# A change to a kernel

A Trainium2 kernel in raw Bass. Each change is traced through the code before it is run; then its result is given, and at the end why.

## The inputs

From the reference program:

~~~python
D_MODEL = 1024
BATCH = 1
SEQ = 256
DEPTH = 1
DEC_BATCH = 8
DEC_SEQ = 1
PAST_LEN = 256
PAGE_SIZE = 128
H_A = 4
DK_A = 128
DV_A = 128
W_A = H_A * DV_A
HGRN_CHUNK = 64
H_B = 4
DK_B = 64
DV_B = 2 * DK_B
QK_B = H_B * 2 * DK_B
W_B = H_B * DV_B
Q_BLOCK = 128
NEG_INF = -1e30
N_EXPERTS = 32
TOP_K = 4
D_FF = D_MODEL
SWIGLU_LIMIT = 7.0
SWIGLU_ALPHA = 1.702
MOE_BLOCK = 128
EPS = 1e-6
IN_SPLITS = (W_A, 2 * W_A, 3 * W_A, 4 * W_A, 4 * W_A + QK_B, 4 * W_A + 2 * QK_B,
             4 * W_A + 2 * QK_B + W_B, 4 * W_A + 2 * QK_B + W_B + D_MODEL)
D_IN = 4 * W_A + 2 * QK_B + W_B + 2 * D_MODEL
kernel_name = 'hgrn2_diffattn_moe_decoder_step'
~~~

The reference program's inputs, by name, type and shape:

~~~text
x_prompt: float32 [1, 256, 1024]
x_sample: float32 [8, 1, 1024]
cache_k: float32 [1, 20, 128, 4, 128]
cache_v: float32 [1, 20, 128, 4, 128]
state_hgrn: float32 [1, 8, 4, 128, 128]
page_table: int32 [8, 2]
c_prompt: float32 [1, 1024]
c_sample: float32 [8, 1024]
w_mod: float32 [1, 1024, 6144]
b_mod: float32 [1, 6144]
g_pre_mix: float32 [1, 1024]
g_post_mix: float32 [1, 1024]
g_pre_ffn: float32 [1, 1024]
g_post_ffn: float32 [1, 1024]
w_in: float32 [1, 1024, 5632]
hgrn_lb: float32 [2, 512]
g_hgrn: float32 [1, 4, 128]
lam_q1: float32 [1, 64]
lam_k1: float32 [1, 64]
lam_q2: float32 [1, 64]
lam_k2: float32 [1, 64]
g_subln: float32 [1, 128]
w_proj_a: float32 [1, 512, 1024]
w_proj_b: float32 [1, 512, 1024]
w_out: float32 [1, 1024, 1024]
w_router: float32 [1, 1024, 32]
b_router: float32 [1, 32]
w_gate_up: float32 [1, 32, 1024, 2048]
b_gate_up: float32 [1, 32, 2048]
w_down: float32 [1, 32, 1024, 1024]
b_down: float32 [1, 32, 1024]
~~~

## The kernel

This version passes the check below. Parts that the changes do not touch are left out, as marked.

~~~python
import math
from contextlib import ExitStack
import numpy as np
import concourse.bass as bass
from concourse import mybir
F32 = mybir.dt.float32
BF16 = mybir.dt.bfloat16
I32 = mybir.dt.int32
U32 = mybir.dt.uint32
ALU = mybir.AluOpType
ACT = mybir.ActivationFunctionType
AX = mybir.AxisListType.X
P = 128
D = 1024
# ... lines 15 to 18 left out
NCH = 3
# ... lines 20 to 27 left out
E = 32
TOPK = 4
M = 32
MAXB = E + T * TOPK // M + 1
# ... lines 32 to 38 left out
UNIT = 4096
NSLOT = 10
NU = 6
NLOAD = E * NU
LAST_ROWS = [(0, 2), (2, 3), (3, 4)]
D_IN = 5632
CONST_WIDTHS = [("ident", 128), ("onehot_e", E), ("ones", 128), ("tri", 128), ("iota_slot", M), ("iota_e", E),
# ... lines 46 to 53 left out
def constants():
# ... lines 55 to 59 left out
    put("ident", np.eye(P))
# ... lines 61 to 83 left out
    put("onehot_e", (p[:, None] % E == np.arange(E)[None, :]).astype(np.float32))
# ... lines 85 to 110 left out
AUX = {n: i for i, n in enumerate(AUX_ORDER)}
# ... lines 112 to 114 left out
def build(nc, a, o):
    ctx = ExitStack()
    with ctx:
# ... lines 118 to 120 left out
        def S(name):
            if name not in sems:
                sems[name] = ctx.enter_context(nc.semaphore(name))
            return sems[name]
# ... lines 125 to 168 left out
        PB = [ctx.enter_context(nc.psum_tensor(f"PB{i}", [P, 512], F32)) for i in range(8)]
        def C(name, rows=P):
            at, w = CONST[name]
            return cst[0:rows, at:at + w]
        ident = C("ident")
# ... lines 174 to 223 left out
        wrA = C("scan")[:, 0:KC * E].rearrange("p (k e) -> p k e", k=KC)
# ... lines 225 to 239 left out
        for n, w in (("ssq", 3), ("rs", 3), ("lb", 12), ("omlb", 4), ("lam", 8), ("egl", 16), ("nm", 16),
                     ("l", 16), ("r", 16), ("snm", 1), ("sl", 1), ("sr", 1), ("top", 24), ("idx", 24),
                     ("idf", 24), ("ge", 12), ("gs", 3), ("gr", 3), ("g", 12), ("grel", 12),
                     ("nb", 32), ("incl", 32), ("cmp", 32), ("first", NCH), ("y2", 6), ("vaT", 32), ("vbT", 32),
# ... lines 244 to 247 left out
        def sv(n, lo=0, hi=None, rows=P, r0=0):
            s, w = sm[n]
            return small[r0:rows, s + lo:s + (w if hi is None else hi)]
        mo = {}
# ... lines 252 to 256 left out
        mo["y_part"] = cst[:, CONST["scan"][0] - 64:CONST["scan"][0] + 448]
        mo["eq"] = attf[:, 0:NCH * TOPK * M]
        mo["Pm"] = attf[:, 384:384 + NCH * M]
        mo["PgT"] = attf[:, 480:480 + T]
        b_down = [gpre[:, :], gpost[:, :]]
        gate_T = C("tri")[:, 0:NCH * E]
# ... lines 263 to 275 left out
        ffn_scale = [(0, 768, attf), (768, D, C("sbias")[:, 0:256])]
# ... lines 277 to 286 left out
        def own_cols_of(rows, j):
            return rows.rearrange("t (u g w) -> t g u w", u=4, g=4)[:, j]
        def x1_of(c):
            return x1_last if c == 1 else wide[:, 2 * D:3 * D]
        x1r = big[:, 3 * UNIT:3 * UNIT + 256]
        g2r = big[:, 4 * UNIT:4 * UNIT + 2 * D].rearrange("p (s d) -> p s d", s=2)
        outr = big[:, 5 * UNIT:5 * UNIT + NCH * D].rearrange("p (c d) -> p c d", c=NCH)
        out_sq = big[:, 2 * UNIT:2 * UNIT + 512]
        acc_of = {(0, 0): PB[0], (0, 1): PB[1], (1, 0): PB[2], (1, 1): PB[3]}
        GU = PB[4]
        DN, MISC, ACC2 = (PB[5 + ((AUX["rt1"] + 2) + i) % 3] for i in range(3))
        def acc(c, half):
            return acc_of[c, half][:, :]
# ... lines 300 to 328 left out
        def _(sp):
            wmod = a["w_mod"][0].rearrange("(k p) n -> p k n", p=P)
            win = a["w_in"][0].rearrange("(k p) n -> p k n", p=P)
            def load_unit(n):
                e, u = n // NU, n % NU
# ... lines 334 to 402 left out
            for n in range(NSLOT, NLOAD):
                e, u = (n - NSLOT) // NU, (n - NSLOT) % NU
                if n == NSLOT or u == 0:
                    before = sp.value_load(used_tab[0:1, e:e + 1], min_val=0, max_val=NU * MAXB)
                sp.wait_ge(S("w_used"), before + (u + 1))
                if n < NLOAD - 1:
                    load_unit(n)
                else:
                    src = a["w_down"][0, E - 1, 4 * P:8 * P, :].rearrange("(p r) n -> p (r n)", r=4)
                    for i, (r0, r1) in enumerate(LAST_ROWS):
                        cols = slice(r0 * D, r1 * D)
                        sp.dma_start(unit_slot(n)[:, cols], src[:, cols]).then_inc(S(f"piece{i}_landed"), 16)
            before = sp.value_load(used_tab[0:1, E - 2:E - 1], min_val=0, max_val=NU * MAXB)
            sp.wait_ge(S("w_used"), before + NU)
            sp.dma_start(g2r[:, 0, :], bass.AP(g_rows.tensor, 9 * D, [[0, P], [1, D]])).then_inc(S("g2_loaded"), 16)
            for j in range(4):
                cols = slice(j * 256, (j + 1) * 256)
                sp.dma_start(x1r[32 * j:32 * j + NS, :], x_spill[:, cols]).then_inc(S("x1_back"), 16)
                sp.dma_start(g2r[32 * j:32 * j + NS, 1, 0:256], g_rows[1, 1:9, cols]).then_inc(S("g2_loaded"), 16)
            for j in range(2):
                sp.wait_ge(S("final_ready"), 3)
                sp.dma_start(o[1][:, 0, j * 256:(j + 1) * 256], outr[32 * j:32 * j + NS, 2, 0:256]
# ... lines 425 to 427 left out
        def _(pool):
# ... lines 429 to 496 left out
            pool.tensor_copy(tri_h, C("tri")).then_inc(S("sel_ready"), 1)
            pool.tensor_copy(ones_h, C("ones")).then_inc(S("sel_ready"), 1)
            pool.wait_ge(S("rows_stored"), 144)
            pool.dma_start(G[:, 0, :], bass.AP(g_rows.tensor, 0, [[0, P], [1, D]])).then_inc(S("g1_loaded"), 16)
            for c in range(2):
                pool.dma_start(x1_of(c), a["x_prompt"][0, c * P:(c + 1) * P, :]).then_inc(S("g1_loaded"), 16)
# ... lines 503 to 525 left out
            pool.tensor_copy(sel[:, :], C("onehot_e", 96)).then_inc(S("sel_ready"), 1)
# ... lines 527 to 534 left out
        def _(pe):
# ... lines 536 to 545 left out
            def tr(out, in_, n=P):
                return pe.transpose(out, in_, ident[0:n, 0:n])
# ... lines 548 to 554 left out
            def first_bias(bank, kind):
                pe.wait_ge(S("bmod_loaded"), 16)
                for j in range(4):
                    pe.matmul(bank[32 * j:32 * j + 32, 0:256], ident[0:4, j:j + 1].to_broadcast([4, 32]),
                              mod[0:4, 0, kind * 256:(kind + 1) * 256], start=True, stop=False,
                              tile_position=(0, 32 * j))
# ... lines 561 to 598 left out
            def first_unit_cols():
                bank = begin("b4")
                pe.wait_ge(S("r4_ready"), 1)
                for j in range(4):
                    mm = pe.matmul(bank[:, 9 * j:9 * j + 9], r4_rows[:, j * P:(j + 1) * P], C("onehot_e")[:, 0:9],
# ... lines 604 to 718 left out
            def value_rows(name):
# ... lines 720 to 722 left out
                full(pe.matmul(bank[0:NS, :], C("selt"), tok[:, :], start=True, stop=True))
            def sample_rows(name):
                bank = begin(name)
                pe.wait_ge(S("proj_free" if name == "vas" else "kk_ready"), PROJ["vas"] + 1 if name == "vas" else 1)
                for h in range(H):
                    out = bank[32 * h:32 * h + NS, 0:P]
                    if name == "vas":
                        mm = pe.matmul(out, C("selt"), tok[:, h * P:(h + 1) * P], start=True, stop=True,
                                       tile_position=(0, 32 * h))
                    else:
                        mm = pe.matmul(out, KK[:, h, TP:T], ident, start=True, stop=True, tile_position=(0, 32 * h))
                full(mm)
            def value_cols(name):
                bank = begin(name)
                for h in range(H):
                    mm = pe.matmul(bank[:, h * NS:(h + 1) * NS], tok[:, h * P:(h + 1) * P], C("selt"),
                                   start=True, stop=True)
                full(mm)
            def outer(pair, b):
# ... lines 742 to 744 left out
                for i in range(2):
                    r = 32 * (2 * pair + i)
                    full(pe.matmul(banks[i][:, :], tok[r:r + NS, 0:P], vm[r:r + NS, 4 * b:4 * b + 4, :],
                                   start=True, stop=True, tile_position=(r, 0)))
# ... lines 749 to 776 left out
            def sample_scores():
# ... lines 778 to 783 left out
                full(pe.matmul(bank[0:64, PAST:PAST + 1], self_lhs, C("ones")[:, 0:1], start=True, stop=True))
# ... lines 785 to 801 left out
            def sample_outputs():
                bank = begin("sv")
                pe.wait_ge(S("vals_ready"), 1)
                for h in range(H):
                    mm = pe.matmul(bank[:, h * NS:(h + 1) * NS], vals[:, h * P:(h + 1) * P],
                                   C("onehot_e")[:, h:E:H], start=True, stop=True)
                full(mm)
            def state_outputs():
                bank = begin("so")
                pe.wait_ge(S("vals_ready"), 2)
                for h in range(H):
                    mm = pe.matmul(bank[:, h * NS:(h + 1) * NS], vals[:, h * P:(h + 1) * P],
                                   C("onehot_e")[:, 0:NS], start=True, stop=True)
                full(mm)
            def head_sums(branch, sq):
                for i in range(3):
                    bank = begin(f"n{branch}{i}")
                    pe.wait_ge(S(f"sq{branch}_ready"), 1)
                    full(pe.matmul(bank[:, 0:352], C("ones"), sq[:, i * 352:(i + 1) * 352], start=True, stop=True))
# ... lines 821 to 829 left out
            def logit_consts():
                bank = begin("lc")
                pe.wait_ge(S("samples_act"), 1)
                full(pe.matmul(bank[:, 0:E], C("onehot_e")[:, 0:1].to_broadcast([P, P]), sv("lcon", E, 2 * E),
# ... lines 834 to 849 left out
            in_tok(6, [(rows_from, "qs", QT, slice(TP, T), NS)],
                   [(rows_from, "tok0", KT_, slice(0, P), P)],
                   [(rows_from, "tok1", KT_, slice(P, 2 * P), P)],
                   [(rows_from, "toks", KT_, slice(TP, T), NS)],
# ... lines 854 to 907 left out
            def group_sum(name, sums, step):
                bank = begin(name)
                pe.wait_ge(S("samples_act"), step)
                for j in range(4):
                    mm = pe.matmul(bank[32 * j:32 * j + 32, 0:1], C("onehot_e"), sums, start=True, stop=True)
# ... lines 913 to 929 left out
            def x1_T(c, *names):
                for i, name in enumerate(names):
                    bank = begin(name)
                    pe.wait_ge(S("x1_half"), 2 * c + i + 1)
                    for q in range(4):
                        k = 4 * i + q
                        mm = tr(bank[:, q * P:(q + 1) * P], x1_of(c)[:, k * P:(k + 1) * P])
# ... lines 937 to 945 left out
            def logits(c):
                bank = begin(f"rt{c}")
                pe.wait_ge(S(f"x1T{c}_copied"), 3)
                full(pe.matmul(bank[:, 0:E], lparts[:, c, :], C("onehot_e"), start=True, stop=True))
            def zero(bank, n):
                pe.matmul(bank[:, 0:n], zeros[:, :], biases[:, 0:n], start=True, stop=False)
            def add_zeros(n):
                for _ in range(n):
                    pe.matmul(acc(0, 0), zeros[:, :], biases[:, 0:512], start=False, stop=False)
            out_samples()
            out_rows(0, 0, 0, 2)
            group_sum("sm0", sv("y2", 4, 5), 2)
# ... lines 958 to 973 left out
            for half in range(2):
                zero(acc(0, half), 512)
            add_zeros(3)
            cols = [GU[:, c * E:(c + 1) * E] for c in range(NCH)]
            sums = DN[:, 0:E]
            pe.wait_ge(S("sel_ready"), 2)
            pe.wait_ge(S("mask_ready"), 2)
            for j in range(4):
                pe.matmul(cols[2][32 * j:32 * j + 32, :], tri_h[0:32, 0:32], mask_h[0:32, 2, :],
                          start=True, stop=True, tile_position=(0, 32 * j))
            for c in range(2):
                pe.matmul(cols[c], ones_h[0:32, :], mask_h[0:32, 2, :], start=True, stop=False, tile_position=(0, 0))
# ... lines 986 to 991 left out
            for half in range(2):
                zero(acc(1, half), 512)
            logits(1)
            pe.matmul(sums, ones_h[0:32, :], mask_h[0:32, 2, :], start=True, stop=False, tile_position=(0, 0))
# ... lines 996 to 1000 left out
            def down_biases():
                pe.wait_ge(S("bdown_loaded"), 16 * 8)
                pe.wait_ge(S("gate_T_ready"), 1)
                for c in range(2):
                    for half in range(2):
                        for j in range(4):
                            rows = slice(32 * j, 32 * j + 32)
                            pe.matmul(acc(c, half)[rows, :], gate_T[rows, c * E:(c + 1) * E], b_down[half][rows, :],
                                      start=False, stop=False, tile_position=(32 * j, 32 * j))
                for j in range(4):
                    rows = slice(32 * j, 32 * j + 32)
                    pe.matmul(ACC2[32 * j:32 * j + NS, 0:256], gate_T[rows, 3 * E - NS:3 * E],
                              b_down[j // 2][rows, (j % 2) * 256:(j % 2 + 1) * 256],
                              start=False, stop=False, tile_position=(32 * j, 32 * j))
            def groups(row):
                return row.rearrange("p (t u h j c) -> p t j h u c", t=2, u=2, h=2, j=2)
            def gather():
# ... lines 1018 to 1022 left out
                for j in range(4):
                    rows = slice(32 * j, 32 * j + 32)
                    by_row = sh2[rows, :].rearrange("t (u i r) -> t u r i", u=4, r=2)
                    mm = pe.matmul(MISC[rows, 0:256], mo["Pm"][rows, 2 * M:3 * M], by_row, start=False, stop=True,
                                   tile_position=(32 * j, 32 * j))
                mm.then_inc(S("gathered"), 1)
            def scatter_prompt(last, chunks=(0, 1)):
                for c in chunks:
                    for half in range(2):
                        rows = slice(64 * half + 32 * c, 64 * half + 32 * c + 32)
                        mm = pe.matmul(acc(c, half), mo["PgT"][rows, c * P:(c + 1) * P], mo["y"][rows, :],
                                       start=False, stop=last, tile_position=(64 * half + 32 * c, 0))
                return mm
            def scatter_samples(last):
                for j in range(4):
                    rows = slice(32 * j, 32 * j + 32)
                    mm = pe.matmul(ACC2[32 * j:32 * j + NS, 0:256], mo["PgT"][rows, TP:T],
                                   mo["y"][rows, (j % 2) * 256:(j % 2 + 1) * 256], start=False, stop=last,
                                   tile_position=(32 * j, 32 * j))
                mm.then_inc(S("scattered"), 1)
            def gates_T():
                for c in range(2):
                    for j in range(4):
                        pe.matmul(GU[32 * j:32 * j + 32, c * P:(c + 1) * P], mo["Pg"][:, c * M:(c + 1) * M],
                                  ident, start=True, stop=True, tile_position=(0, 32 * j))
                for j in range(4):
                    mm = pe.matmul(GU[32 * j:32 * j + 32, TP:T], mo["Pg"][0:32, 2 * M:3 * M], C("selt", 32),
                                   start=True, stop=True, tile_position=(0, 32 * j))
                mm.then_inc(S("gates_turned"), 1)
            def gate_up(e, b):
                    pe.wait_ge(S("xT_ready"), b + 1)
                    pe.wait_ge(S("pgT_ready"), b + 1)
                    for j in range(4):
                        pe.matmul(GU[32 * j:32 * j + 32, :], sel[:, e:e + 1].to_broadcast([96, M]), groups(biases[:, :])[:, j // 2, j % 2],
                                  start=True, stop=False)
                    for u in range(4):
                        pe.wait_ge(*unit_landed(e * NU + u))
                        w = unit_slot(e * NU + u)
                        for r in range(2):
                            for j in range(4):
                                mm = pe.matmul(GU[32 * j:32 * j + 32, :], mo["xT"][:, (2 * u + r) * M:(2 * u + r + 1) * M],
                                               groups(w[:, r * 2 * D:(r + 1) * 2 * D])[:, j // 2, j % 2],
                                               start=False, stop=(u == 3 and r == 1))
                        mm.then_inc(S("w_used"), 1)
            def rest(e, b):
                    pe.wait_ge(S("P_ready"), b + 2)
                    pe.wait_ge(S("y_ready"), b + 1)
# ... lines 1070 to 1074 left out
                    pe.wait_ge(S("sig_ready"), b + 1)
                    gates_T()
                    pe.wait_ge(S("actT_ready"), b + 1)
                    for u in range(2):
                        in_pieces = e * NU + 4 + u == NLOAD - 1
                        if not in_pieces:
                            pe.wait_ge(*unit_landed(e * NU + 4 + u))
                        w = unit_slot(e * NU + 4 + u)
                        for r in range(4):
                            if in_pieces:
                                for i, (r0, _r1) in enumerate(LAST_ROWS):
                                    if r == r0:
                                        pe.wait_ge(S(f"piece{i}_landed"), 16 * (len(UNITS[i::4]) + 1))
                            for half in range(2):
                                j = 2 * half + r % 2
                                mm = pe.matmul(DN[32 * j:32 * j + 32, :], mo["actT"][:, (4 * u + r) * M:(4 * u + r + 1) * M],
                                               w[:, r * D + half * 512:r * D + (half + 1) * 512],
                                               start=(u == 0 and r < 2), stop=(u == 1 and r >= 2))
                        mm.then_inc(S("w_used"), 1)
            add_zeros(2)
            pe.wait_ge(S("P_ready"), 1)
            pe.wait_ge(S("h2_ready"), NCH)
            gather()
            pe.wait_ge(S("aux_free"), AUX["rt1"] + 1)
            zero(ACC2, 256)
            pe.wait_ge(S("sel_ready"), 3)
            blocks_of_first = pe.alloc_register("blocks_of_first")
            pe.reg_mov(blocks_of_first, 1)
            pe.wait_ge(S("samples_act"), 7)
            for e in range(E):
                if e == 2:
                    down_biases()
                if e == 0:
                    with pe.Fori(0, blocks_of_first) as b:
                        gate_up(e, b)
                        pe.wait_ge(S("tab_ready"), 1)
                        pe.reg_load(blocks_of_first, tab[0:1, 1:2])
                        rest(e, b)
                    continue
                first = pe.value_load(tab[0:1, e:e + 1], min_val=0, max_val=MAXB)
                last = pe.value_load(tab[0:1, e + 1:e + 2], min_val=1, max_val=MAXB)
                with pe.Fori(first, last) as b:
                    gate_up(e, b)
# ... lines 1118 to 1138 stand in the diff
        @block.scalar
        def _(act):
            chain = {}
            def do(ins, sem="act_link"):
                chain[sem] = chain.get(sem, 0) + 1
                ins.then_inc(S(sem), 1)
                act.wait_ge(S(sem), chain[sem])
            for dst, src in ((vrows[VG1:VG1 + 8, :], a["g_pre_mix"].rearrange("a (k p) -> (a k) p", p=P)),
                             (vrows[VG2:VG2 + 8, :], a["g_pre_ffn"].rearrange("a (k p) -> (a k) p", p=P)),
                             (vrows[VLB:VLB + 8, :], a["hgrn_lb"].rearrange("a (k p) -> (a k) p", p=P)),
                             (vrows[VGA:VGA + 4, :], a["g_hgrn"][0]),
                             (vrows[VGB:VGB + 1, :], a["g_subln"])):
                act.dma_start(dst, src).then_inc(S("small_loaded"), 16)
            act.dma_start(x[0:NS, 2, :], a["x_sample"][:, 0, :]).then_inc(S("x_loaded"), 16)
            act.wait_ge(S("vt_ready"), 1)
            do(act.activation(VTs[:, 0:72], VT[:, 0:72], ACT.Sigmoid), "csig_ready")
            act.wait_ge(S("ssq_zero"), 1)
            do(act.activation(sv("sl"), eps[:, :], ACT.Sqrt))
            act.wait_ge(S("x_loaded"), 32)
            for c in (0, 2):
                n = rows_of[c]
                do(act.activation(hTf[0:n, 0:D], x[0:n, c, :], ACT.Square,
                                  accum_out=sv("ssq", c, c + 1, n)))
            act.wait_ge(S("ssq_zero"), 2)
            do(act.activation(sv("rs"), sv("ssq"), ACT.Sqrt, scale=1.0 / D, bias=eps[:, :]), "rms_ready")
            act.wait_ge(S("xn_ready"), 1)
            do(act.activation(xn[0:NS, 2, :], x[0:NS, 2, :], ACT.Copy, scale=sv("rs", 2, 3, NS)), "xn_ready")
            for k in range(KC):
                act.wait_ge(S("aux_full"), AUX[f"xt{k}"] + 1)
                act.wait_ge(S("aux_free"), AUX[f"xt{k}"])
                do(act.activation(hT[:, k, :], aux(f"xt{k}")[:, 0:T], ACT.Copy))
                act.nop().then_inc(S("aux_free"), 1)
            act.wait_ge(S("vt_ready"), 2)
            do(act.activation(sv("lb", 4, 12), sv("lb", 4, 12), ACT.Exp), "lbe_ready")
            def bank(name):
                i = PROJ[name]
                act.wait_ge(S("proj_full"), i + 1)
                return PB[i % 4]
            def take(dst, name, j, func=ACT.Copy, **kw):
                do(act.activation(dst[:, j, :], bank(f"{name}{j % 8}")[:, 0:T], func, **kw), "proj_free")
            def prompt_exp(h, m):
                i = 2 * h + m
                act.wait_ge(S("s_ready"), i + 1)
                for q, (lo, hi) in enumerate(((0, P), (P, 3 * P))):
                    c = 2 * i + q
                    s = att[h % 2][:, m, lo:hi]
                    do(act.activation(s, s, ACT.Exp, bias=sv("nm", c, c + 1), accum_out=sv("l", c, c + 1)), "p_ready")
            def take_rows(name, dst):
                for c in range(2):
                    do(act.activation(dst[:, c, :], bank(f"{name}{c}")[:, :], ACT.Copy), "proj_free")
                if name == "va":
                    act.wait_ge(S("aux_full"), AUX["vbT"] + 1)
                do(act.activation(tok[:, :], bank(f"{name}s")[:, :], ACT.Copy), "proj_free")
# ... lines 1192 to 1236 left out
            do(act.activation(sP, sP, ACT.Exp, bias=sv("snm", rows=64), accum_out=sv("sl", rows=64)), "sp_ready")
# ... lines 1238 to 1241 left out
            for j in range(KC):
                if j == 3:
                    act.wait_ge(S("ob_ready"), 1)
                    do(act.activation(KDf, OBf, ACT.Square), "sqb_ready")
# ... lines 1246 to 1251 left out
            do(act.activation(ETf, OAf, ACT.Square), "sqa_ready")
# ... lines 1253 to 1259 left out
            def y_square(c, i):
                act.wait_ge(S("yo_full"), 2 * c + i + 2)
                do(act.activation(squares[:, :], PB[2 * c + i][:, :], ACT.Square,
                                  accum_out=sv("y2", 2 * c + i, 2 * c + i + 1)), "squares_ready")
            def x1_square(c, i):
                act.wait_ge(S("x1_half"), 2 * c + i + 1)
                cols = slice(i * 512, (i + 1) * 512)
                do(act.activation(squares[:, :], x1_of(c)[:, cols], ACT.Square,
                                  accum_out=sv("s2", 2 * c + i, 2 * c + i + 1)), "squares_ready")
# ... lines 1269 to 1277 left out
            def x1T_copy(c, i, name):
                act.wait_ge(S("aux_full"), AUX[name] + 1)
                act.wait_ge(S("aux_free"), AUX[name])
                do(act.activation(hT[:, 4 * i:4 * i + 4, c * P:(c + 1) * P],
                                  aux(name)[:, :].rearrange("p (k t) -> p k t", k=4), ACT.Copy), f"x1T{c}_copied")
                act.nop().then_inc(S("aux_free"), 1)
            def parts_copy(c):
                act.wait_ge(S("aux_full"), AUX[f"l{c}"] + 1)
                act.wait_ge(S("aux_free"), AUX[f"l{c}"])
                do(act.activation(lparts[:, c, :], aux(f"l{c}")[:, 0:P], ACT.Copy), f"x1T{c}_copied")
# ... lines 1288 to 1292 left out
            do(act.activation(sv("lcon", E, 2 * E), aux("lp")[:, 0:E], ACT.Copy), "samples_act")
            act.nop().then_inc(S("aux_free"), 1)
            act.wait_ge(S("yo_full"), 1)
            do(act.activation(squares[:, 0:256], PB[4][:, 0:256], ACT.Square, accum_out=sv("y2", 4, 5)), "samples_act")
            group_root("rs", "sm0")
            act.wait_ge(S("sx1_ready"), 1)
            do(act.activation(squares[:, 0:256], sx1, ACT.Square, accum_out=sv("s2", 4, 5)), "samples_act")
            group_root("rs2", "sm1")
            act.wait_ge(S("aux_full"), AUX["xs"] + 1)
            do(act.activation(h2sT, aux("xs")[:, 0:256], ACT.Copy), "samples_act")
            act.nop().then_inc(S("aux_free"), 1)
            for i in range(2):
                y_square(0, i)
            sum_root("rs", 0, 1)
            for i in range(2):
                x1_square(0, i)
            sum_root("rs2", 0, 2)
            for i in range(2):
                x1T_copy(0, i, f"xa{i}")
            y_square(1, 0)
            parts_copy(0)
            y_square(1, 1)
            sum_root("rs", 1, 3)
            for i in range(2):
                x1_square(1, i)
            x1T_copy(1, 0, "xb0")
            sum_root("rs2", 1, 4)
            x1T_copy(1, 1, "xb1")
            parts_copy(1)
            act.wait_ge(S("P_ready"), 1)
            do(act.activation(places.rearrange("p c e -> p (c e)"), GU[:, 0:NCH * E], ACT.Copy), "samples_act")
            for step, c in enumerate(CHUNKS):
                act.wait_ge(S("top_ready"), step + 1)
                do(act.activation(sv("ge", 4 * c, 4 * c + 4), sv("top", 8 * c, 8 * c + 4), ACT.Exp,
                                  bias=sv("gr", c, c + 1), accum_out=sv("gs", c, c + 1)), "ge_ready")
            act.wait_ge(S("tab_ready"), 1)
            nblocks = act.value_load(tab[0:1, E:E + 1], min_val=1, max_val=MAXB)
            before_last = act.value_load(tab[0:1, E + 1:E + 2], min_val=1, max_val=MAXB)
            def gate_block(b):
                act.wait_ge(S("w_used"), b * NU + 4)
                for h in range(2):
                    sig = act.activation(mo["sig"][64 * h:64 * h + 64, :], GU[0:64, h * 256:(h + 1) * 256], ACT.Sigmoid,
                                         scale=ALPHA)
                sig.then_inc(S("sig_ready"), 1)
                act.wait_ge(S("gates_turned"), b + 2)
                act.activation(mo["PgT"], GU[:, 0:T], ACT.Copy).then_inc(S("pgT_ready"), 1)
            def down_block(b):
                act.wait_ge(S("w_used"), b * NU + NU)
                act.wait_ge(S("y_ready"), b + 1)
                act.activation(mo["y_part"], DN[:, :], ACT.Copy).then_inc(S("y_copied"), 1)
            with act.Fori(0, before_last) as b:
                gate_block(b)
# ... lines 1345 to 1368 stand in the diff
            act.wait_ge(S("final_ready"), 3)
            for j in range(2, 4):
                act.dma_start(o[1][:, 0, j * 256:(j + 1) * 256], outr[32 * j:32 * j + NS, 2, 0:256]
                              ).then_inc(S("samples_stored"), 16)
            act.wait_ge(S("out_stored"), 16 * 4)
            act.wait_ge(S("samples_stored"), 16 * 4)
            act.wait_ge(S("tok_stored"), 16 * 3)
            act.wait_ge(S("st_stored"), 16)
            for h in range(2):
                act.wait_ge(S(f"s0_{h}_stored"), 32)
        @block.vector
        def _(dve):
            chain = {}
            def do(ins, sem="dve_link"):
                chain[sem] = chain.get(sem, 0) + 1
                ins.then_inc(S(sem), 1)
                dve.wait_ge(S(sem), chain[sem])
            def bank(name):
                dve.wait_ge(S("aux_full"), AUX[name] + 1)
                return aux(name)
            def ts(out, in_, s1, s2, op0, op1=None, sem="dve_link"):
                do(dve.tensor_scalar(out, in_, s1, s2, op0, op1) if op1 is not None
                   else dve.tensor_scalar(out, in_, s1, None, op0), sem)
            def tt(out, x0, x1, op, sem="dve_link"):
                do(dve.tensor_tensor(out, x0, x1, op), sem)
            def stt(out, x0, s, x1, op0, op1, sem="dve_link"):
                do(dve.scalar_tensor_tensor(out, x0, s, x1, op0, op1), sem)
            def copy(out, in_, sem="dve_link"):
                do(dve.tensor_copy(out, in_), sem)
            do(dve.memset(zeros[:, :], 0.0))
            do(dve.memset(biases[:, 0:512], 0.0), "zeros_ready")
            do(dve.memset(small[:, :], 0.0))
            do(dve.memset(eps[:, :], EPS), "ssq_zero")
            do(dve.memset(cT[:, :, :], 0.0))
            do(dve.memset(SH1p[:, :, :], 0.0))
            copy(VT[:, 0:NV], bank("vt")[:, 0:NV])
            dve.nop().then_inc(S("aux_free"), 1)
            dve.nop().then_inc(S("vt_ready"), 1)
            l0, l1 = VT[:, VLB:VLB + 4], VT[:, VLB + 4:VLB + 8]
            tt(sv("lb", 0, 4), l0, l1, ALU.max)
            tt(sv("lb", 4, 8), l0, sv("lb", 0, 4), ALU.subtract)
            tt(sv("lb", 8, 12), l1, sv("lb", 0, 4), ALU.subtract)
            dve.nop().then_inc(S("vt_ready"), 1)
            dve.wait_ge(S("csig_ready"), 1)
# ... lines 1413 to 1418 left out
            do(dve.reciprocal(sv("rs"), sv("rs")), "xn_ready")
            for c in range(2):
                ts(xn[:, c, :], x[:, c, :], sv("rs", c, c + 1), None, ALU.mult)
            dve.nop().then_inc(S("xn_ready"), 1)
            def mod_rows(g):
# ... lines 1424 to 1430 left out
                else:
                    tt(mod[64:128, g, :], mod[64:128, g, :], gpost[64:128, :], ALU.mult)
                    stt(mod[0:64, g, :], mod[0:64, g, :], 1.0, gpre[0:64, :], ALU.add, ALU.mult)
                dve.nop().then_inc(S("mod_free"), 1)
            def scale_cols(A, b4, kind, gains):
                src = b4.rearrange("p (q j r) -> p j q r", q=4, j=4)[:, 2 * kind:2 * kind + 2, :, 0:9]
                for j in range(2):
                    g = VT[:, gains + 4 * j:gains + 4 * j + 4].unsqueeze(2).to_broadcast([P, 4, 9])
                    stt(A[:, 4 * j:4 * j + 4, :], src[:, j], 1.0, g, ALU.add, ALU.mult)
# ... lines 1440 to 1450 left out
            for q in range(2):
                g = VT[:, VG1 + q:VG1 + 8:2].unsqueeze(2).to_broadcast([P, 4, 9])
                stt(A1[:, q:KC:2, :], src[:, q], 1.0, g, ALU.add, ALU.mult)
# ... lines 1454 to 1460 left out
            do(dve.reciprocal(sv("lb", 0, 4), sv("lb", 0, 4)))
# ... lines 1462 to 1490 left out
            for i in range(2):
                cols = slice(i * D, (i + 1) * D)
# ... lines 1493 to 1519 left out
            def difference(h):
                s = att[h % 2]
                dve.wait_ge(S("p_ready"), 4 * h + 4)
                do(dve.reciprocal(sv("r", 4 * h, 4 * h + 4), sv("l", 4 * h, 4 * h + 4)))
                ts(sv("r", 4 * h + 2, 4 * h + 4), sv("r", 4 * h + 2, 4 * h + 4), sv("lam", 4, 5), None, ALU.mult)
                for q, (lo, hi) in enumerate(((0, P), (P, 3 * P))):
                    r0, r1 = sv("r", 4 * h + q, 4 * h + q + 1), sv("r", 4 * h + 2 + q, 4 * h + 3 + q)
                    ts(s[:, 0, lo:hi], s[:, 0, lo:hi], r0, None, ALU.mult)
                    stt(pr(h)[:, lo:hi], s[:, 1, lo:hi], r1, s[:, 0, lo:hi], ALU.mult, ALU.add)
# ... lines 1529 to 1574 left out
            for h in range(H):
                do(dve.tensor_tensor_scan(GC[:, h, :], C("scan"), LN[:, h, :], 0.0, ALU.mult, ALU.add))
# ... lines 1577 to 1592 left out
            for m in range(2):
                ts(self_lhs4[:, :, :, m], self_prod, C("maps")[:, m:m + 1], None, ALU.mult)
            dve.nop().then_inc(S("self_ready"), 1)
            out_b(1)
            tt(sP, bank("ss")[0:64, 0:PAST + 1], C("sbias", 64), ALU.add)
            free()
            do(dve.tensor_reduce(sv("snm", rows=64), sP, AX, ALU.max, negate=True))
# ... lines 1600 to 1607 left out
            do(dve.reciprocal(sv("sr", rows=64), sv("sl", rows=64)))
            lamc = C("lamc", 64)
            stt(sv("coef", rows=64), lamc[:, 1:2], sv("lam", 4, 5, 64), lamc[:, 0:1], ALU.mult, ALU.add)
            tt(sv("sr", rows=64), sv("sr", rows=64), sv("coef", rows=64), ALU.mult)
            ts(sC, C("pair", 64), sv("sr", rows=64), None, ALU.mult)
# ... lines 1613 to 1622 left out
            for c in range(2):
                b = bank(f"as{c}")
                for h in range(H):
                    do(dve.copy_predicated(A_rows[:, c, h, :], C("causal").bitcast(U32), b[:, h * P:(h + 1) * P]))
                free()
            def chunk_state(c):
                b = bank(f"kv{c}")
                for h in range(H):
# ... lines 1631 to 1633 left out
                    else:
                        i = h * NHC + c
                        stt(SA[:, c, h, :], SA[:, c - 1, h, :], sv("egl", i, i + 1), kv, ALU.mult, ALU.add)
                free()
            def diagonals():
                tt(vm, bank("vas")[:, 0:P].unsqueeze(1).to_broadcast([P, NS, P]),
                   C("onehot_e")[:, 0:NS].unsqueeze(2).to_broadcast([P, NS, P]), ALU.mult, "vm_ready")
                free()
            def sample_states(pair, b2):
                for h in range(2 * pair, 2 * pair + 2):
                    dve.wait_ge(S(f"s0_{h % 2}_loaded"), 16 * (pair + 1))
                    b = bank(f"ou{h}{b2}")
                    for i in range(4):
                        s = 4 * b2 + i
                        stt(S0[:, h % 2, s, :], S0[:, h % 2, s, :], FG[:, h, TP + s:TP + s + 1],
# ... lines 1649 to 1652 left out
            def head_sum(branch, msf):
                for i in range(3):
                    cols = slice(i * 352, (i + 1) * 352)
# ... lines 1656 to 1658 left out
            def head_norm(branch, OT, ms, msf):
# ... lines 1660 to 1662 left out
                else:
                    for h in range(H):
                        stt(OT[:, h, :], OT[:, h, :], sv("gsl"), ms[:, h, :], ALU.mult, ALU.mult)
# ... lines 1666 to 1710 left out
            for h in range(H):
                stt(OA[:, h, :], OA[:, h, :], VT[:, VGA + h:VGA + h + 1], agT[:, h, :], ALU.mult, ALU.mult)
# ... lines 1713 to 1722 left out
            def y_gain(c, i):
                dve.wait_ge(S("squares_ready"), 4 * c + i + 1)
                dve.wait_ge(S("g1_loaded"), 48)
                cols = slice(i * 512, (i + 1) * 512)
                tt(xn[:, c, cols], PB[2 * c + i][:, :], G[:, 0, cols], ALU.mult)
            def sum_y(c):
                dve.wait_ge(S("squares_ready"), 4 * c + 2)
                tt(sv("rs", c, c + 1), sv("y2", 2 * c, 2 * c + 1), sv("y2", 2 * c + 1, 2 * c + 2), ALU.add,
                   "squares_summed")
            def residual(c):
                dve.wait_ge(S("roots_ready"), 2 * c + 1)
                do(dve.reciprocal(sv("rs", c, c + 1), sv("rs", c, c + 1)))
                for i in range(2):
                    cols = slice(i * 512, (i + 1) * 512)
                    stt(x1_of(c)[:, cols], xn[:, c, cols], sv("rs", c, c + 1), x1_of(c)[:, cols], ALU.mult, ALU.add,
# ... lines 1738 to 1742 left out
            def root2(c):
                dve.wait_ge(S("roots_ready"), 2 * c + 2)
                do(dve.reciprocal(sv("rs2", c, c + 1), sv("rs2", c, c + 1)))
            def gained_rows(c, parts=ffn_scale):
                dve.wait_ge(S("ffn_loaded"), 16 * 4)
                for lo, hi, row in parts:
                    tt(xn[:, c, lo:hi], x1_of(c)[:, lo:hi], row, ALU.mult)
            def h2_rows(c):
                for lo, hi, row in ffn_shift:
                    stt(xn[:, c, lo:hi], xn[:, c, lo:hi], sv("rs2", c, c + 1), row, ALU.mult, ALU.add)
                dve.nop().then_inc(S("h2_ready"), 1)
            def read_logits(c):
                stt(lg[:, c, :], bank(f"rt{c}")[:, 0:E], sv("rs2", c, c + 1), sv("lcon", 0, E), ALU.mult, ALU.add)
                dve.wait_ge(S("aux_free"), AUX[f"rt{c}"])
                free()
            def route(c):
# ... lines 1759 to 1761 left out
                if c == 2:
                    ts(sv("idf", 8 * c, 8 * c + 8), sv("idf", 8 * c, 8 * c + 8), C("valid")[:, 0:1], C("valid")[:, 1:2],
                       ALU.mult, ALU.add)
                tt(onehot[:, c, :, :], C("iota_e").unsqueeze(1).to_broadcast([P, TOPK, E]),
# ... lines 1766 to 1775 left out
            do(dve.reciprocal(sv("rs", 2, 3), sv("rs", 2, 3)))
            stt(sx1, sh2, sv("rs", 2, 3), sx1, ALU.mult, ALU.add, "sx1_ready")
# ... lines 1778 to 1783 left out
            do(dve.reciprocal(sv("rs2", 2, 3), sv("rs2", 2, 3)))
            stt(sh2, sh2, sv("rs2", 2, 3), sshift, ALU.mult, ALU.add, "h2_ready")
# ... lines 1786 to 1812 left out
            iota = C("iota_slot").unsqueeze(1).to_broadcast([P, NCH * TOPK, M])
# ... lines 1814 to 1821 left out
            pos = GU[:, 0:NCH * E].rearrange("p (c e) -> p c e", c=NCH)
            do(dve.memset(mo["PgT"], 0.0), "pgT_ready")
            dve.wait_ge(S("counts_full"), 1)
            stt(sv("first"), pos[:, :, 0], 1.0, mask_h[:, :, 0], ALU.add, ALU.mult)
            do(dve.scalar_tensor_tensor(P3, C("iota_slot").unsqueeze(1).to_broadcast([P, NCH, M]), 1.0,
# ... lines 1827 to 1829 left out
            tt(over, DN[:, 0:E].unsqueeze(2).to_broadcast([P, E, 9]),
               C("steps").unsqueeze(1).to_broadcast([P, E, 9]), ALU.is_gt)
            do(dve.tensor_reduce(sv("nb"), over, AX, ALU.add))
            do(dve.tensor_tensor_scan(sv("incl"), C("ones")[:, 0:E], sv("nb"), 0.0, ALU.mult, ALU.add))
# ... lines 1834 to 1836 left out
            copy(tab[0:1, 1:E + 1], sv("incl", rows=1))
            ts(tab[0:1, E + 1:E + 2], sv("incl", E - 1, E, rows=1), -1.0, None, ALU.add)
            ts(used_tab[0:1, :], sv("incl", rows=1), -1.0, float(NU), ALU.add, ALU.mult)
# ... lines 1840 to 1842 left out
            do(dve.memset(mo["y"], 0.0), "y_ready")
# ... lines 1844 to 1846 left out
            stt(place, sv("cmp").unsqueeze(1).to_broadcast([P, NCH, E]), float(M), places, ALU.mult, ALU.add)
            tt(picked, onehot, place.unsqueeze(2).to_broadcast([P, NCH, TOPK, E]), ALU.mult)
            do(dve.tensor_reduce(sv("grel"), picked.rearrange("p c k e -> p (c k) e"), AX, ALU.add))
            ts(sv("grel", 2 * TOPK, 3 * TOPK), sv("grel", 2 * TOPK, 3 * TOPK), C("valid")[:, 1:2], None, ALU.add)
            do(dve.tensor_tensor(eq3, iota, g3, ALU.is_equal))
            for step, c in enumerate(CHUNKS):
                dve.wait_ge(S("ge_ready"), step + 1)
                do(dve.reciprocal(sv("gs", c, c + 1), sv("gs", c, c + 1)))
                ts(sv("ge", 4 * c, 4 * c + 4), sv("ge", 4 * c, 4 * c + 4), sv("gs", c, c + 1), None, ALU.mult)
                pick = picked[:, c, :, :]
                tt(pick, onehot[:, c, :, :], sv("ge", 4 * c, 4 * c + 4).unsqueeze(2).to_broadcast([P, TOPK, E]), ALU.mult)
                do(dve.tensor_reduce(lg[:, c, :], pick.rearrange("p k e -> p e k"), AX, ALU.add))
            do(dve.transpose(gate_T, lg.rearrange("p c e -> p (c e)")))
            dve.nop().then_inc(S("gate_T_ready"), 1)
            nblocks = dve.value_load(tab[0:1, E:E + 1], min_val=1, max_val=MAXB)
            before_last = dve.value_load(tab[0:1, E + 1:E + 2], min_val=1, max_val=MAXB)
            def expert_block(b):
                dve.tensor_tensor(eqG3, eq3, ge3, ALU.mult).then_inc(S("eqG_ready"), 1)
                dve.tensor_scalar(sv("grel"), sv("grel"), float(-M), None, ALU.add).then_inc(S("grel_moved"), 1)
                dve.wait_ge(S("eqG_ready"), b + 1)
                dve.wait_ge(S("grel_moved"), b + 1)
                dve.tensor_tensor(eq3, iota, g3, ALU.is_equal).then_inc(S("eq_ready"), 1)
                dve.wait_ge(S("eq_ready"), b + 1)
                dve.wait_ge(S("gathered"), b + 1)
                dve.tensor_reduce(P3, eq_sum, AX, ALU.add).then_inc(S("P_ready"), 1)
                dve.wait_ge(S("gates_turned"), b + 1)
                dve.tensor_reduce(Pg3, eqG_sum, AX, ALU.add).then_inc(S("pg_ready"), 1)
                dve.wait_ge(S("w_used"), b * NU + 4)
                for h in range(2):
                    lin = dve.tensor_scalar(mo["lin"][64 * h:64 * h + 64, :], GU[64:128, h * 256:(h + 1) * 256],
                                            1.0 + LIMIT, 1.0 - LIMIT, ALU.min, ALU.max)
                lin.then_inc(S("lin_ready"), 1)
                dve.wait_ge(S("lin_ready"), b + 1)
                dve.wait_ge(S("sig_ready"), b + 1)
                for h in range(2):
                    rows = slice(64 * h, 64 * h + 64)
                    lin = dve.scalar_tensor_tensor(mo["lin"][rows, :], GU[0:64, h * 256:(h + 1) * 256], LIMIT,
                                                   mo["lin"][rows, :], ALU.min, ALU.mult)
                lin.then_inc(S("gu_free"), 1)
                dve.wait_ge(S("gu_free"), b + 1)
                dve.scalar_tensor_tensor(mo["lin"], mo["sig"], SIG_MAX, mo["lin"], ALU.min, ALU.mult
                                         ).then_inc(S("act_ready"), 1)
                dve.wait_ge(S("act_ready"), b + 1)
                dve.transpose(mo["actT"].rearrange("p (k m) -> p k m", m=M),
                              mo["lin"].rearrange("p (u i r) -> p u r i", u=2, r=4)).then_inc(S("actT_ready"), 1)
                dve.wait_ge(S("gathered"), b + 2)
                dve.transpose(mo["xT"], MISC[:, 0:256]).then_inc(S("xT_ready"), 1)
            with dve.Fori(0, before_last) as b:
                expert_block(b)
                dve.wait_ge(S("y_copied"), b + 1)
                for j in range(4):
                    rows, other = slice(32 * j, 32 * j + 32), slice(32 * (j ^ 1), 32 * (j ^ 1) + 32)
# ... lines 1899 to 1930 stand in the diff
        "lam_q1", "lam_k1", "lam_q2", "lam_k2", "g_subln", "w_proj_a", "w_proj_b", "w_out",
        "w_router", "b_router", "w_gate_up", "b_gate_up", "w_down", "b_down"]
_OUTS = [(1, TP, D), (NS, 1, D), (1, 1, TP, H, DV), (1, 1, TP, H, DV), (1, 1, H, P, DV),
         (1, NS, 1, H, DV), (1, NS, 1, H, DV), (1, NS, H, P, DV)]
def kernel(**inputs):
    import concourse.bacc as bacc
    from concourse.bass_utils import run_bass_kernel_spmd
    nc = bacc.Bacc("TRN2", target_bir_lowering=False, num_devices=1)
    arrays, aps = {}, {}
    given = {n: np.ascontiguousarray(inputs[n]) for n in _INS}
    given["consts"] = constants()
    for name, v in given.items():
        arrays[f"in_{name}"] = v
        aps[name] = nc.dram_tensor(f"in_{name}", v.shape, mybir.dt.from_np(v.dtype), kind="ExternalInput").ap()
    outs = [nc.dram_tensor(f"out_{i}", s, F32, kind="ExternalOutput").ap() for i, s in enumerate(_OUTS)]
    build(nc, aps, outs)
    r = run_bass_kernel_spmd(nc, [arrays], core_ids=[0])
    return tuple(r.results[0][f"out_{i}"] for i in range(len(_OUTS)))
~~~

## The check

Each version is built for the chip and then run in the instruction-level simulator with its race detector on. The run must end, and the outputs must be finite and agree with the reference within bounds. A version can fail by a data race, a semaphore race, a deadlock, NaN or inf, wrong values, a read of memory that it has not written, or a refusal by the build. The simulator fills memory that was never written with NaN and refuses most reads of bytes that still belong to an earlier tile. The race detector takes semaphore waits and drains, with what follows from them, as order. Queue order serves between TensorE's matmuls and transposes, except in the row-tile case below; on another engine it does not order a compute instruction's write after an earlier compute instruction's read, whatever the distance. It also counts as data races, when nothing orders them, two engines on one PSUM bank and 32-partition quadrant, reads included; two matmuls from different row tiles of one tiling mode into one bank and quadrant; and two Pool instructions in which different Q7 cores both read or both write the same 16 partitions, the cores being counted from each operand's start partition. A wait on an engine's compute instruction covers its earlier compute instructions. Most reads of SBUF or PSUM bytes last written under another tensor's name are refused, padding included.

## Change 1, to the kernel above

~~~diff
--- before.py
+++ after.py
@@ -1118,21 +1118,22 @@
                     rest(e, b)
             nblocks = pe.value_load(tab[0:1, E:E + 1], min_val=1, max_val=MAXB)
             pe.wait_ge(S("pgT_ready"), nblocks + 1)
+            pe.matmul(GU[0:32, 0:P], C("onehot_e"), ident, start=True, stop=True)
             pe.wait_ge(S("y_copied"), nblocks)
-            pe.matmul(GU[0:32, 0:P], C("onehot_e"), ident, start=True, stop=True)
+            pe.wait_ge(S("y_ready"), nblocks + 1)
+            for c in range(2):
+                for half in range(2):
+                    rows = slice(64 * half, 64 * half + 64)
+                    mm = pe.matmul(acc(c, half), mo["PgT"][rows, c * P:(c + 1) * P], mo["y_part"][rows, :],
+                                   start=False, stop=True, tile_position=(64 * half, 0))
+                mm.then_inc(S("scattered"), 1)
             for j in range(4):
                 rows = slice(64 * (j // 2), 64 * (j // 2) + 64)
                 mm = pe.matmul(ACC2[32 * j:32 * j + NS, 0:256], mo["PgT"][rows, TP:T],
                                mo["y_part"][rows, (j % 2) * 256:(j % 2 + 1) * 256], start=False, stop=True,
                                tile_position=(64 * (j // 2), 32 * j))
             mm.then_inc(S("scattered"), 1)
-            for c in range(2):
-                for half in range(2):
-                    rows = slice(64 * half, 64 * half + 64)
-                    mm = pe.matmul(acc(c, half), mo["PgT"][rows, c * P:(c + 1) * P], mo["y_part"][rows, :],
-                                   start=False, stop=True, tile_position=(64 * half, 0))
-                mm.then_inc(S("scattered"), 1)
-            pe.wait_ge(S("m2_ready"), 1)
+            pe.wait_ge(S("m2_ready"), 5)
             for j in range(4):
                 mm = pe.matmul(GU[32 * j:32 * j + 32, 0:1], C("onehot_e"), sv("y2", 4, 5), start=True, stop=True)
             mm.then_inc(S("samples_summed"), 1)
@@ -1345,24 +1346,30 @@
                 down_block(b)
             gate_block(before_last)
             do(act.activation(sv("sl"), eps[:, :], ACT.Sqrt))
-            down_block(before_last)
-            act.wait_ge(S("scattered"), nblocks + 1)
-            do(act.activation(out_sq[:, 0:256], ACC2[:, 0:256], ACT.Square, accum_out=sv("y2", 4, 5)), "m2_ready")
-            for c in range(2):
-                act.wait_ge(S("scattered"), nblocks + 2 + c)
-                for half in range(2):
-                    if half:
-                        act.wait_ge(S("gain_read"), 2 * c + 2)
-                    do(act.activation(out_sq, acc(c, half), ACT.Square,
-                                      accum_out=sv("y2", 2 * c + half, 2 * c + half + 1)), "m2_ready")
+            act.wait_ge(S("w_used"), before_last * NU + NU)
+            act.wait_ge(S("y_ready"), before_last + 1)
+            act.activation(mo["y_part"][:, 0:256], DN[:, 0:256], ACT.Copy).then_inc(S("y_copied"), 1)
+            def m2_square(c, half):
+                do(act.activation(out_sq, acc(c, half), ACT.Square,
+                                  accum_out=sv("y2", 2 * c + half, 2 * c + half + 1)), "m2_ready")
             def root(c):
                 act.wait_ge(S("m2_summed"), c + 1)
                 do(act.activation(sv("rs", c, c + 1), sv("ssq", c, c + 1), ACT.Sqrt, scale=1.0 / D,
                                   bias=eps[:, :]), "mrms_ready")
+            act.wait_ge(S("scattered"), nblocks + 1)
+            m2_square(0, 0)
+            act.wait_ge(S("gain_read"), 1)
+            m2_square(0, 1)
+            act.wait_ge(S("scattered"), nblocks + 2)
+            m2_square(1, 0)
             root(0)
+            act.wait_ge(S("gain_read"), 3)
+            m2_square(1, 1)
+            act.wait_ge(S("scattered"), nblocks + 3)
+            do(act.activation(out_sq[:, 0:256], ACC2[:, 0:256], ACT.Square, accum_out=sv("y2", 4, 5)), "m2_ready")
+            root(1)
             act.wait_ge(S("samples_summed"), 1)
             do(act.activation(sv("rs", 2, 3), GU[:, 0:1], ACT.Sqrt, scale=1.0 / D, bias=eps[:, :]), "mrms_ready")
-            root(1)
             for c in range(2):
                 act.wait_ge(S("final_ready"), c + 1)
                 act.dma_start(o[0][0, c * P:(c + 1) * P, :], outr[:, c, :]).then_inc(S("out_stored"), 16)
@@ -1899,32 +1906,39 @@
                     mm = dve.tensor_tensor(mo["y"][rows, :], DN[rows, :], mo["y_part"][other, :], ALU.add)
                 mm.then_inc(S("y_ready"), 1)
             expert_block(before_last)
+            dve.wait_ge(S("w_used"), before_last * NU + NU)
+            dve.tensor_copy(mo["y_part"][:, 256:512], DN[:, 256:512]).then_inc(S("y_ready"), 1)
             dve.wait_ge(S("x1_back"), 64)
             dve.wait_ge(S("g2_loaded"), 80)
             def gained(c, half):
                 cols = slice(half * 512, (half + 1) * 512)
                 tt(outr[:, c, cols], acc(c, half), g2r[:, 0, cols], ALU.mult, "gain_read")
             def summed(c):
-                dve.wait_ge(S("m2_ready"), 2 * c + 3)
+                dve.wait_ge(S("m2_ready"), 2 * c + 2)
                 tt(sv("ssq", c, c + 1), sv("y2", 2 * c, 2 * c + 1), sv("y2", 2 * c + 1, 2 * c + 2), ALU.add,
                    "m2_summed")
-            def finished(c):
+            def inverted(c):
                 do(dve.reciprocal(sv("rs", c, c + 1), sv("rs", c, c + 1)))
-                stt(outr[:, c, :], outr[:, c, :], sv("rs", c, c + 1), x1_of(c), ALU.mult, ALU.add, "final_ready")
+            dve.wait_ge(S("scattered"), nblocks + 1)
+            gained(0, 1)
             dve.wait_ge(S("m2_ready"), 1)
+            gained(0, 0)
+            summed(0)
+            dve.wait_ge(S("scattered"), nblocks + 2)
+            gained(1, 1)
+            dve.wait_ge(S("m2_ready"), 3)
+            gained(1, 0)
+            dve.wait_ge(S("mrms_ready"), 1)
+            inverted(0)
+            dve.wait_ge(S("scattered"), nblocks + 3)
             tt(outr[:, 2, 0:256], ACC2[:, 0:256], g2r[:, 1, 0:256], ALU.mult, "gain_read")
-            for c in range(2):
-                dve.wait_ge(S("scattered"), nblocks + 2 + c)
-                gained(c, 1)
-                dve.wait_ge(S("m2_ready"), 2 * c + 2)
-                gained(c, 0)
-                summed(c)
-            dve.wait_ge(S("mrms_ready"), 1)
-            finished(0)
+            summed(1)
+            stt(outr[:, 0, :], outr[:, 0, :], sv("rs", 0, 1), x1_of(0), ALU.mult, ALU.add, "final_ready")
             dve.wait_ge(S("mrms_ready"), 2)
-            do(dve.reciprocal(sv("rs", 2, 3), sv("rs", 2, 3)))
+            inverted(1)
+            stt(outr[:, 1, :], outr[:, 1, :], sv("rs", 1, 2), x1_of(1), ALU.mult, ALU.add, "final_ready")
             dve.wait_ge(S("mrms_ready"), 3)
-            finished(1)
+            inverted(2)
             stt(outr[:, 2, 0:256], outr[:, 2, 0:256], sv("rs", 2, 3), x1r, ALU.mult, ALU.add, "final_ready")
 _INS = ["x_prompt", "x_sample", "cache_k", "cache_v", "state_hgrn", "page_table", "c_prompt", "c_sample",
         "w_mod", "b_mod", "g_pre_mix", "g_post_mix", "g_pre_ffn", "g_post_ffn", "w_in", "hgrn_lb", "g_hgrn",
~~~

### Trace

1. Hunks in diff order.
 - PE tail: the dummy matmul into `GU[0:32, 0:P]` moves ahead of the `y_copied` wait. A wait `y_ready >= nblocks + 1` is added. The prompt scatters (PB0..PB3) go before the ACC2 scatter, and the `m2_ready` wait goes from 1 to 5.
 - ACT tail: `down_block(before_last)` is replaced by a copy of `DN[:, 0:256]` into `y_part[:, 0:256]`. The squares are reordered to (0,0), (0,1), (1,0), (1,1), ACC2, and the roots to 0, 1, samples.
 - DVE tail: a new `tensor_copy` takes `DN[:, 256:512]` into `y_part[:, 256:512]` and increments `y_ready`. The gains, sums and reciprocals are reordered, and the ACC2 product now waits on `scattered >= nblocks + 3`.

2. Block numbers. `tab[0:1, E+1:E+2]` is `incl` minus 1, so `before_last = nblocks - 1`. Example: nblocks = 40, before_last = 39. `y_ready` gets 1 from the memset of `mo["y"]` and 39 from the loop, which makes 40. The new DVE copy makes 41. PE waits for `nblocks + 1` = 41, which is met only with the new copy. ACT waits for `before_last + 1` = 40, which the loop already gives. No count is missing.

3. `y_copied`: 39 in the loop and one more from the new ACT copy make 40. PE waits for `nblocks` = 40. Together with `y_ready` = 41 both halves of `y_part` are written before the scatters read `mo["y_part"][rows, :]`. That dependency closes.

4. Does the moved dummy matmul into GU meet a reader? ACT's last read of GU is the `PgT` copy, covered by `pe.wait_ge(S("pgT_ready"), nblocks + 1)` (memset plus 40 copies = 41). DVE's last reads of GU end at `gu_free`. They precede `actT_ready`, for which PE waited inside `rest`. The sequence closes with those two waits. GU is not DN, so leaving the `y_copied` wait until later does not affect it.

5. Overwriting `y_part`. ACT's copy must follow DVE's reads of `y_part` in block 38. Those end with `mm.then_inc(S("y_ready"), 1)`, and ACT waits for 40, so it is ordered. DVE's copy into columns 256:512 follows ACT's block 38 write through `y_copied`. DVE's own earlier reads are covered by later self-waits in `expert_block`, such as `eqG_ready >= b + 1`, since a wait on an engine's compute instruction covers its earlier compute instructions. The two new writes touch disjoint columns. In SBUF this closes.

6. The two new reads of DN. ACT runs `act.wait_ge(S("w_used"), before_last * NU + NU)`, `act.wait_ge(S("y_ready"), before_last + 1)`, then reads `DN[:, 0:256]`. DVE runs `dve.wait_ge(S("w_used"), before_last * NU + NU)`, then reads `DN[:, 256:512]`. With the example numbers both wait for `w_used >= 240`, that is, for PE's last down matmul. DN is one 2 KiB bank, `[P, 512]` in F32, and both reads cover all 128 partitions, hence all four quadrants. Does anything order one after the other?
 - From ACT to DVE: the copy increments only `y_copied`. After `expert_block(before_last)` DVE has no `y_copied` wait before its copy. Inside that `expert_block` the only ACT signal is `sig_ready >= 40`, which comes from `gate_block`, ahead of the DN copy.
 - From DVE to ACT: the new copy raises `y_ready` from 40 to 41, while ACT waits only for 40, which was there before.
 - Through PE: PE waits for both copies, but signals neither before it starts.
 Both engines are released by the same increment and may read the bank together. Disjoint columns do not help: the Trainium skill (PSUM page) says collisions go by bank and 32-partition quadrant, ScalarE read with VectorE read included, disjoint columns of the bank too. The old code had only ACT read DN at this point. The question stays open: this is an unordered pair.

7. The squares on PB0..PB3. `scattered`: the base of `nblocks` is the one in the old waits. The prompt chunk 0 scatter gives nblocks + 1, chunk 1 gives + 2, ACC2 gives + 3. For chunk 0, ACT squares PB0 while DVE takes PB1. ACT waits for `gain_read >= 1` before PB1, and DVE waits for `m2_ready >= 1` before PB0. For chunk 1, PB2 is square 3 and DVE's `gained(1, 1)` on PB3 is gain 3. ACT waits for 3 before PB3, DVE waits for `m2_ready >= 3` before PB2. No bank is shared at once.

8. Sums. `summed(0)` waits for 2, `summed(1)` for 4, and squares 1, 2 and 3, 4 are those chunks'. PE's wait for 5 covers the ACC2 square that writes `y2[4:5]`. `mrms_ready` counts root 0, root 1, samples as 1, 2, 3; `inverted(0)`, `(1)`, `(2)` wait in that order. `final_ready` order is unchanged: chunk 0, chunk 1, samples. No cycle: ACT's `root(1)` needs `summed(1)`, which needs only square 4 and DVE's ACC2 product, both free of `root(1)`.

9. ACC2. ACT: `act.wait_ge(S("scattered"), nblocks + 3)` then the square of `ACC2[:, 0:256]`, the fifth `m2_ready`. DVE: `mrms_ready >= 1`, `inverted(0)`, `scattered >= nblocks + 3`, then `tt(outr[:, 2, 0:256], ACC2[:, 0:256], ...)`. Is there an order? The `mrms_ready` wait covers ACT only up to `root(0)`. ACT's `gain_read >= 3` covers DVE only up to `gained(1, 1)`. The old product came after `m2_ready >= 1`, which then meant the ACC2 square. In the new code that count means PB0's square, and no wait for 5 stands before the product. `summed(1)`, with its wait for 4, comes after it. So ACT and DVE can read ACC2's bank together, same bytes and all quadrants.

10. Weighing. Counts, dependencies in SBUF and the absence of a cycle all hold. Two pairs of PSUM reads by ScalarE and VectorE are unordered: DN at the last block, met first, and ACC2 in the finish. The check counts two engines on one bank and quadrant as a data race, reads included, and neither pair depends on the schedule for lacking order. The forecast is a data race reported at the DN copies, ahead of any wrong value.

Verdict before the run: it fails with a data race (chance of passing: 4 in 100).

### Result

The version failed with a data race.

~~~text
PsumBankConflict: PSUM bank conflict (core 0): Activation READ(PB6) and the earlier DVE READ(PB6) both use PSUM bank 6, partitions 0-31, and nothing orders them: the earlier instruction is DVE instruction #1151 and engine Activation is only synchronized with DVE instructions through #1149.
Prior Instruction I-8979 : DVE TensorCopy wait:S[w_used]>=R[DVE_tmp_8976] out=[dt.float32@cst_set+2346:[[2721, 128], [1, 256]]] in=[dt.float32@PB6_set+256:[[512, 128], [1, 256]]]  update:S[y_ready]++1
Current Instruction I-7786 : ACT Activation wait:S[y_ready]>=R[Activation_tmp_7783] out=[dt.float32@cst_set+2090:[[2721, 128], [1, 256]]] in=[dt.float32@PB6_set:[[512, 128], [1, 256]], 0, 1, 0] func=ActivationFunctionType.Copy  update:S[y_copied]++1
~~~

## Trying a fix

Step 6 found it: PB6 is DN, #1151 is DVE's new copy, and Activation's `y_ready` wait reaches DVE only through #1149. ACT must count DVE's copy, `before_last + 2`. Step 9's ACC2 pair is the same slip; DVE's product needs `m2_ready` at 5.

~~~diff
--- before.py
+++ after.py
@@ -1348,5 +1348,5 @@
             do(act.activation(sv("sl"), eps[:, :], ACT.Sqrt))
             act.wait_ge(S("w_used"), before_last * NU + NU)
-            act.wait_ge(S("y_ready"), before_last + 1)
+            act.wait_ge(S("y_ready"), before_last + 2)
             act.activation(mo["y_part"][:, 0:256], DN[:, 0:256], ACT.Copy).then_inc(S("y_copied"), 1)
             def m2_square(c, half):
@@ -1932,4 +1932,5 @@
             inverted(0)
             dve.wait_ge(S("scattered"), nblocks + 3)
+            dve.wait_ge(S("m2_ready"), 5)
             tt(outr[:, 2, 0:256], ACC2[:, 0:256], g2r[:, 1, 0:256], ALU.mult, "gain_read")
             summed(1)
~~~

With 40 blocks ACT now waits for 41, which only DVE's copy completes; that copy needs nothing from ACT's, so no cycle arises. The fifth `m2_ready` is the ACC2 square; before it ACT needs `m2_summed` 1 and `gain_read` 3, both given before DVE's new wait. The split copy and prompt-first order stay. The remaining risk is a fault in left-out lines or an order hidden behind the first message; it looks small. Chance of passing: 90 in 100.

The patched version passed the check.

The run confirms that both pairs are now ordered under the check; neither hunk was tested alone, and the patched version was not run on a chip. It cures the fault and gives up two overlaps: the two `DN` copies now run in turn, as do the `ACC2` square and product.

One reading is false: "Activation's `y_ready` wait reaches DVE only through #1149". That wait reaches only block 38's add. By the printed order, #1149 is likely the last block's `actT` transpose, reached through PE's `actT_ready` wait and `w_used`.

## Why change 1 failed

The deciding rule is two engines on one bank and 32-partition quadrant, reads included. The check states it, and so does the Trainium skill's PSUM page. Before the change ACT alone read `DN` in the last block, and `m2_ready >= 1`, then the `ACC2` square, held back DVE's product.

A chip would likely be harmed too (not run): one increment releases both reads, and the PSUM page reports error 1004 and mostly wrong data for colliding reads, disjoint columns included.

The trace in hindsight. Step 6 decided the case and holds: the first run stopped at that pair.

Step 9 named a second unordered pair on `ACC2`, which the first run stopped before reaching. The patched version orders it with `m2_ready >= 5`, so no run shows that pair failing by itself; the printed lines show that nothing ordered it.

Step 7 took the base of `scattered` from the old waits, since some PE lines are left out.

To carry over. When two engines access one PSUM bank and 32-partition quadrant, reads included, check that some wait or drain orders them. Splitting an evacuation by columns of one bank does not replace that order; different banks or different quadrants need none. When squares or products are reordered, recount which event each old semaphore value now stands for.
